# A change to a kernel

A Trainium2 kernel in raw Bass. Each change is traced through the code before it is run; then its result is given, and at the end why.

## The inputs

From the reference program:

~~~python
D_MODEL = 1024
BATCH = 1
SEQ = 512
DEPTH = 2
DEC_BATCH = 8
DEC_SEQ = 1
PAST_LEN = 1024
PAGE_SIZE = 128
N_A_LAYERS = DEPTH // 2
N_B_LAYERS = DEPTH - N_A_LAYERS
A_HEADS = 8
A_DK = D_MODEL // A_HEADS
A_DV = D_MODEL // A_HEADS
CONV_W = 4
CHUNK = 64
A_QKV = 2 * A_HEADS * A_DK + A_HEADS * A_DV
A_IN = A_QKV + A_HEADS * A_DV + 2 * A_HEADS
B_HEADS = 16
B_KV_HEADS = 4
B_HD = D_MODEL // B_HEADS
B_GROUP = B_HEADS // B_KV_HEADS
WINDOW = 128
BLOCK = 128
ROT_DIM = B_HD // 4
ROPE_THETA = 500000.0
D_FF = 2816
N_EXPERTS = 8
TOP_K = 2
D_FF_EXPERT = 1024
N_DENSE = (DEPTH + 1) // 2
N_MOE = DEPTH // 2
EPS = 1e-6
kernel_name = "yoco_gdn_swa_sink_moe_step"
~~~

The reference program's inputs, by name, type and shape:

~~~text
x_prompt: float32 [1, 512, 1024]
x_sample: float32 [8, 1, 1024]
state_conv: float32 [1, 8, 3, 3072]
state_delta: float32 [1, 8, 8, 128, 128]
cache_k_win: float32 [8, 128, 4, 64]
cache_v_win: float32 [8, 128, 4, 64]
a_norm: float32 [1, 1024]
a_w_in: float32 [1, 1024, 4112]
a_conv_w: float32 [1, 4, 3072]
a_A_log: float32 [1, 8]
a_dt_bias: float32 [1, 8]
a_o_norm: float32 [1, 128]
a_w_out: float32 [1, 1024, 1024]
kv_norm: float32 [1024]
w_kv: float32 [1024, 512]
k_norm: float32 [64]
b_norm: float32 [1, 1024]
b_w_q: float32 [1, 1024, 1024]
b_q_norm: float32 [1, 64]
b_sinks: float32 [1, 16]
b_w_o: float32 [1, 1024, 1024]
ffn_norm: float32 [2, 1024]
dense_w_gu: float32 [1, 1024, 5632]
dense_w_down: float32 [1, 2816, 1024]
moe_router: float32 [1, 1024, 8]
moe_router_b: float32 [1, 8]
moe_w_gu: float32 [1, 8, 1024, 2048]
moe_w_down: float32 [1, 8, 1024, 1024]
~~~

## The kernel

This version passes the check below. Parts that the changes do not touch are left out, as marked.

~~~python
from contextlib import ExitStack
import numpy as np
import concourse.bass as bass
from concourse import mybir
F32 = mybir.dt.float32
F32R = mybir.dt.float32r
I32 = mybir.dt.int32
ALU = mybir.AluOpType
ACT = mybir.ActivationFunctionType
AX = mybir.AxisListType.X
ds = bass.ds
D = 1024
KT = D // 128
TP, TS = 512, 8
NT = TP + TS
HALF = NT // 2
AH, DK = 8, 128
NQKV = 3 * AH
C = 128
# ... lines 20 to 31 left out
CI, CONE, CU, CM16, CBO, CROT, CD0, CD1, CRD0, CRD1, CFOLD = (128 * i for i in range(11))
CCOS = 128 * 11
CSIN = CCOS + NT
CMASK = CSIN + NT
# ... lines 36 to 48 left out
def constants():
# ... lines 50 to 52 left out
    t[:, CI:CI + 128] = eye
# ... lines 54 to 109 left out
def shared_buffers(nc, ctx):
    c = Core()
    sb = lambda name, shape, dt=F32: ctx.enter_context(nc.sbuf_tensor(name, shape, dt))
    c.sem = lambda name: ctx.enter_context(nc.semaphore(name))
    c.cst = sb("cst", [128, NCST])
# ... lines 115 to 122 left out
    c.P = ctx.enter_context(nc.psum_tensor("P", [128, 8, 512], F32))
# ... lines 124 to 131 left out
def cols(c, at, n=128):
    return c.cst[:, at:at + n]
# ... lines 134 to 137 left out
def load_chunk(c, sp, number, s, src, wait=True):
# ... lines 139 to 150 left out
def gate_and_up(w, width):
    w = w.rearrange("(k p) (g f) -> p g k f", p=128, g=2)
    return lambda at: tuple(w[:, g, :, ds(at, width)] for g in range(2))
def three_products(nc, out, w_hi, w_lo, x_hi, x_lo, first, last):
    for n, (w, x) in enumerate(((w_hi, x_hi), (w_hi, x_lo), (w_lo, x_hi))):
        for b in range(2):
            ins = nc.tensor.matmul(out[:, b], w, x[:, b * HALF:(b + 1) * HALF],
                                   start=(first and n == 0), stop=(last and n == 2))
    return ins
class Stream:
# ... lines 161 to 166 left out
    def start(self, c, sp, wait=True):
        for j in range(2):
            load_chunk(c, sp, self.base + j, j, self.src(0, j), wait)
    def rest(self, c, sp):
        with sp.Fori(1, self.n // 2) as i:
# ... lines 172 to 180 left out
def over(eng, n, body):
    if n > 1:
        with eng.Fori(0, n - 1) as i:
            body(i, False)
    body(n - 1, True)
def from_first(eng, n, body):
    body(0, True)
    if n > 1:
        with eng.Fori(1, n) as i:
# ... lines 190 to 255 left out
def load_phase(nc, c, io, L, sp_work):
    with ExitStack() as ctx:
# ... lines 258 to 263 left out
        with nc.Block() as block:
            @block.sync
            def _(sp):
                sp.dma_start(c.cst[:], io["constants"]).then_inc(in_c, 16)
# ... lines 268 to 290 left out
            def _(pe):
                ident = cols(c, CI)
# ... lines 293 to 302 left out
                for k in range(KT):
                    ins = pe.transpose(c.P[:, 4, k * TS:(k + 1) * TS], xt[0:TS, 4, k * 128:(k + 1) * 128], cols(c, CI)[0:TS, 0:TS])
                ins.then_inc(turned, 1)
                pe.wait_ge(in_v, 16 * 13)
                pe.transpose(c.P[:, 5, 0:NVEC], rows[0:NVEC, :], cols(c, CI)[0:NVEC, 0:NVEC]).then_inc(turned, 1)
                pe.transpose(c.P[:, 6, 0:96], crow[0:96, :], cols(c, CI)[0:96, 0:96]).then_inc(turned, 1)
                pe.wait_ge(in_s, 16)
                for m in range(NQKV):
# ... lines 311 to 313 left out
                    ins = pe.transpose(c.P[:, m // AH, (m % AH) * 24:(m % AH) * 24 + 24],
                                       srow[:, m * 128:(m + 1) * 128], cols(c, CI)[0:24, 0:24])
# ... lines 316 to 331 left out
def project_in_phase(nc, c, norm, st, sp_next, L):
    sem = lambda s: c.sem(f"in_{s}")
    ready, evacuated, convolved, y_free, own = (sem(s) for s in ("ready", "evacuated", "convolved", "y_free", "own"))
    with nc.Block() as block:
# ... lines 336 to 343 left out
        def _(act):
# ... lines 345 to 360 left out
            with act.Fori(1, NQKV // 4) as i:
# ... lines 362 to 373 left out
        def _(dve):
            nc.vector.memset(L.u[:, :, 0:3], 0.0)
            sw = lambda j: L.conv_w[:, j * NQKV:(j + 1) * NQKV].unsqueeze(2).broadcast_to([128, NQKV, TS])
# ... lines 377 to 384 left out
            with dve.Fori(0, NQKV // 4) as i:
                chain = Chain(dve, own, i * 20 + done)
                for j in range(2):
                    st.split_lo(nc, c, dve, i, j + 1)
                    for m in range(2):
                        g = 2 * j + m
                        u, y = L.u[:, g % 2], L.y[:, g % 2]
                        tile = lambda t: t[:, ds(i * 4 + g, 1)].rearrange("p a t -> p (a t)")
                        w = lambda tap: L.conv_w[:, ds(i * 4 + (tap * NQKV + g), 1)]
# ... lines 394 to 409 left out
def gates_phase(nc, c, io, L):
# ... lines 411 to 417 left out
    with nc.Block() as block:
# ... lines 419 to 429 left out
        def _(pe):
# ... lines 431 to 433 left out
            for n in range(NCH):
                ins = pe.transpose(c.P[:, 2, n * 128:(n + 1) * 128], gb[:, n * C:(n + 1) * C], cols(c, CI))
# ... lines 436 to 454 left out
        def _(dve):
# ... lines 456 to 465 left out
            for w_, row in ((0, 0), (1, 32)):
                step.link(nc.vector.tensor_tensor(
                    L.spread[:, w_ * 64:w_ * 64 + 64].rearrange("p (h b) -> p h b", b=TS),
                    gb[:, TP:NT].unsqueeze(1).broadcast_to([128, AH, TS]),
                    cols(c, CI + row, AH).unsqueeze(2).broadcast_to([128, AH, TS]), ALU.mult))
# ... lines 471 to 478 left out
def edge_phase(nc, c, io, L):
    sem = lambda s: c.sem(f"edge_{s}")
    turned, read, stored = sem("turned"), sem("read"), sem("stored")
    with nc.Block() as block:
# ... lines 483 to 490 left out
        def _(pe):
            for part in range(6):
                for m in range(4):
                    ins = pe.transpose(c.P[0:11, part, m * 128:(m + 1) * 128], L.edge[:, part * 4 + m], cols(c, CI))
# ... lines 495 to 500 left out
def head_norm_phase(nc, c, name, tiles, width, rows_buf, mean=True, split=False, picks=None):
# ... lines 502 to 506 left out
    R = n * per
    rows, inv = rows_buf[0:R, 0], rows_buf[0:R, 1]
    def to_rows(t):
        at = (CTALL if per == 1 else CTWIN) + MAXR - per * t
        return c.cst[:, at:at + R]
    with nc.Block() as block:
        @block.scalar
        def _(act):
# ... lines 515 to 519 left out
            nc.scalar.activation(halves(rows), slot(c, 0)[0:R], ACT.Sqrt, scale=1.0 / width if mean else 1.0,
                                 bias=c.cst[0:R, CEPS:CEPS + 1]).then_inc(root, 1)
# ... lines 522 to 526 left out
        def _(pe):
# ... lines 528 to 534 left out
            for t in range(n):
                if t >= 3:
                    pe.wait_ge(scaled, t - 2)
                if per == 1:
                    pick = c.cst[0:R, CI + t:CI + t + 1].broadcast_to([R, 128])
# ... lines 540 to 545 left out
        def _(dve):
            if per > 1:
                nc.vector.tensor_copy(picks[0:R].rearrange("p (r w) -> p r w", w=width),
                                      c.cst[0:R, CI:CI + R].unsqueeze(2).broadcast_to([R, R, width]))
# ... lines 550 to 582 left out
def delta_phase(nc, c, io, L):
# ... lines 584 to 595 left out
    kc, qc, vc, AT, LM, KD, BV, LT, P1, P1T, X, W, P2, P2T, S = B
    g_c, G_c, b_c, e_tok, e_left, e_last, b_dec = L.small
    def per_head(ap):
        return ap[:].unsqueeze(2).broadcast_to([128, AH, C])
    def both(s):
        return c.P[:, 2 * s:2 * s + 2].rearrange("p b (h x) -> p (b h) x", h=4)
    def for_heads(ap):
        return ap.unsqueeze(1).broadcast_to([128, AH, C])
    ident = cols(c, CI)
# ... lines 605 to 608 left out
    with nc.Block() as block:
# ... lines 610 to 615 left out
        def _(pool):
# ... lines 617 to 619 left out
            with pool.Fori(0, NCH) as n:
                st.begin(pool, "pool", n)
                for name, to, at in (("k", kc, AH), ("v", vc, 2 * AH), ("q", qc, 0)):
                    st.done(nc.gpsimd.tensor_copy(to[:], L.qkv[:, at:at + AH, ds(n * C, C)]), "pool", name)
# ... lines 624 to 636 left out
        def _(pe):
            pe.sem_inc(st.sems["pe"], 1)
            pe.wait_ge(cleared, 1)
            with pe.Fori(0, NCH) as n:
                st.begin(pe, "pe", n)
                st.after(pe, n, dve="g")
                for h in range(AH):
                    ins = pe.matmul(both(0)[:, h], g_c[:, h:h + 1].broadcast_to([128, 128]), cols(c, CU), start=True, stop=True)
# ... lines 645 to 700 left out
        def _(act):
            act.sem_inc(st.sems["act"], 1)
            with act.Fori(0, NCH) as n:
                st.begin(act, "act", n)
                last = both(0)[:, :, C - 1]
# ... lines 706 to 711 left out
                exp(e_last[:], last, "e_last")
                exp(e_tok[:], G_c[:], "e_tok")
                exp(e_left[:], e_left[:], "e_left")
                st.after(act, n, pe="v_tok")
                exp(vc[:], both(0), "e_row")
                st.after(act, n, pool="mask_L")
                exp(LM[:], LM[:], "e_L", scale=-1.0)
                st.after(act, n, pool="mask_attn")
                exp(AT[:], AT[:], "e_attn")
                st.after(act, n, dve="B_T")
                copy(LT, 1, "L_T")
                copy(P2, 2, "B2")
                copy(P2T, 3, "B2_T")
                st.after(act, n, pool="E_T", dve="W")
                copy(P1, 2, "B4")
                copy(P1T, 3, "B4_T")
                copy(P2, 2, "B8")
                copy(P2T, 3, "B8_T")
                copy(P1, 2, "N")
                copy(P1T, 3, "N_T")
                copy(P2, 2, "N2")
                copy(P2T, 3, "N2_T")
                copy(P1, 2, "N4")
                copy(P2T, 1, "v_new")
                st.after(act, n, pe="out")
                st.done(nc.scalar.activation(L.qkv[:, 2 * AH:3 * AH, ds(n * C, C)], both(3), ACT.Copy), "act", "out")
        @block.vector
        def _(dve):
            dve.sem_inc(st.sems["dve"], 1)
            with dve.Fori(0, NCH) as n:
                st.begin(dve, "dve", n)
                def tt(step, to, a, b, op):
                    st.done(nc.vector.tensor_tensor(to, a, b, op), "dve", step)
                for name, to, of in (("g", g_c, L.g_tok), ("G", G_c, L.G_tok), ("beta", b_c, L.b_tok)):
                    st.done(nc.vector.tensor_copy(to[:], of[:, n]), "dve", name)
                st.after(dve, n, pe="decay", dve="G")
                tt("diff", AT[:], both(0), per_head(G_c), ALU.subtract)
                tt("left", e_left[:], both(0)[:, :, C - 1], G_c[:], ALU.subtract)
                st.after(dve, n, pe="k_tok", act="e_left")
                tt("k_dec", KD[:], both(1), per_head(e_left), ALU.mult)
                st.done(nc.vector.scalar_tensor_tensor(b_dec[:], e_tok[:], -1.0, b_c[:], ALU.mult, ALU.mult), "dve", "b_dec")
                st.after(dve, n, pe="v_tok", dve="beta")
                tt("b_v", BV[:], both(2), per_head(b_c), ALU.mult)
                st.after(dve, n, pe="kk", act="e_L")
                tt("L_raw", LM[:], both(3), LM[:], ALU.mult)
                st.after(dve, n, dve="L_raw")
                tt("L", LM[:], LM[:], per_head(b_c), ALU.mult)
                st.after(dve, n, dve="L")
                tt("B", P1[:], LM[:], for_heads(cols(c, CM16)), ALU.mult)
                st.after(dve, n, pe="qk", act="e_attn")
                tt("attn", AT[:], both(0), AT[:], ALU.mult)
                tt("q_dec", qc[:], qc[:], vc[:], ALU.mult)
                st.after(dve, n, pe="L_T")
                tt("B_T", P1T[:], both(1), for_heads(cols(c, CM16)), ALU.mult)
                st.after(dve, n, dve="B_T")
                tt("X", X[:], for_heads(ident), P1T[:], ALU.subtract)
                tt("W", W[:], for_heads(ident), P1[:], ALU.subtract)
                for step in ("B2", "B4", "B8"):
                    st.after(dve, n, pe="X_" + step)
                    tt("X_" + step, X[:], X[:], both(0), ALU.add)
                    st.after(dve, n, pe="W_" + step)
                    tt("W_" + step, W[:], W[:], both(1), ALU.add)
                st.after(dve, n, pe="kS", dve="b_dec")
                tt("R_raw", vc[:], both(1), per_head(b_dec), ALU.mult)
                st.after(dve, n, dve="R_raw")
                tt("R", vc[:], vc[:], BV[:], ALU.add)
                for step, op in (("N", ALU.subtract), ("N2", ALU.add), ("N4", ALU.add)):
                    st.after(dve, n, pe="X_" + step)
                    tt("X_" + step, X[:], X[:], both(0), op)
                st.after(dve, n, pe="out", pool="S_dec")
                tt("S", S[:], P2[:], both(2), ALU.add)
def sample_delta_phase(nc, c, io, L):
    sem = lambda s: c.sem(f"step_{s}")
    arrived, stored, pe_step, own, act_step, masked, outer, updated = (sem(s) for s in
        ("arrived", "stored", "pe_step", "own", "act_step", "masked", "outer", "updated"))
    NP = AH * TS
    S, kq, row = L.s_state, L.s_kq, L.s_row
    sm = lambda i: L.s_small[:, i]
    tok = lambda part: L.qkv[:, part * AH:(part + 1) * AH, TP:NT]
    hb = lambda ap: ap.rearrange("p (h b) -> p h b", b=TS)
    E_G, V_MEM, DELTA, DOT, OUT, PROD = range(6)
    with nc.Block() as block:
        @block.sync
# ... lines 795 to 802 stand in the diff
        @block.scalar
        def _(act):
            nc.scalar.activation(sm(E_G), L.gb_sample[:, 0:NP], ACT.Exp).then_inc(act_step, 1)
        @block.tensor
        def _(pe):
            pe.wait_ge(own, 3)
            pe.matmul(c.P[:, 1, 0:NP], cols(c, CONE), sm(PROD), start=True, stop=True).then_inc(pe_step, 1)
            pe.transpose(c.P[0:NP, 2, 0:128], L.s_k[:], cols(c, CI)).then_inc(pe_step, 1)
            pe.wait_ge(arrived, 16 * AH)
            for p in range(NP):
                ins = pe.matmul(c.P[:, 0, 2 * p:2 * p + 2], S[:, p], kq[:, p], start=True, stop=True)
            ins.then_inc(pe_step, 1)
            pe.wait_ge(own, 7)
            pe.transpose(c.P[0:NP, 3, 0:128], sm(DELTA), cols(c, CI)).then_inc(pe_step, 1)
# ... lines 817 to 823 stand in the diff
            chain = Chain(dve, own)
            chain.link(nc.vector.tensor_copy(kq[:, :, 0].rearrange("p (h b) -> p h b", b=TS), tok(1)))
            chain.link(nc.vector.tensor_copy(kq[:, :, 1].rearrange("p (h b) -> p h b", b=TS), tok(0)))
            nc.vector.tensor_copy(hb(L.s_k[:]), tok(1))
            chain.link(nc.vector.tensor_tensor(hb(sm(PROD)), tok(1), tok(0), ALU.mult))
            dve.wait_ge(pe_step, 3)
            dve.wait_ge(act_step, 1)
            chain.link(nc.vector.tensor_copy(sm(DOT), c.P[:, 1, 0:NP]))
            kqS = c.P[:, 0, 0:2 * NP].rearrange("p (n t) -> p n t", t=2)
            chain.link(nc.vector.tensor_tensor(sm(V_MEM), kqS[:, :, 0], sm(E_G), ALU.mult))
            chain.link(nc.vector.tensor_tensor(hb(sm(DELTA)), tok(2), hb(sm(V_MEM)), ALU.subtract))
            chain.link(nc.vector.tensor_tensor(sm(DELTA), sm(DELTA), L.gb_sample[:, NP:2 * NP], ALU.mult))
            chain.link(nc.vector.tensor_tensor(sm(OUT), kqS[:, :, 1], sm(E_G), ALU.mult))
            chain.link(nc.vector.tensor_tensor(sm(V_MEM), sm(DOT), sm(DELTA), ALU.mult))
            chain.link(nc.vector.tensor_tensor(tok(2), hb(sm(OUT)), hb(sm(V_MEM)), ALU.add))
            chain.link(nc.vector.tensor_copy(row[0:NP, 0, :], c.P[0:NP, 2, 0:128]))
# ... lines 840 to 857 stand in the diff
        @block.sync
        def _(sp):
            st.rest(c, sp)
            sp_next(sp)
        @block.tensor
        def _(pe):
            square_tensor(nc, c, pe, st, ready, evacuated)
        @block.scalar
        def _(act):
            st.split_hi(nc, c, act, 0, 0)
            def body(i, last):
                for j in range(2):
                    if not (last and j == 1):
                        st.split_hi(nc, c, act, i, j + 1)
                    act.wait_ge(ready, i * 4 + (2 * j + 2))
            over(act, st.n // 2, body)
        @block.vector
        def _(dve):
            dve.sem_inc(evacuated, 4)
            st.split_lo(nc, c, dve, 0, 0)
            def body(i, last):
                for j in range(2):
                    if not (last and j == 1):
                        st.split_lo(nc, c, dve, i, j + 1)
                    for m in range(2):
                        g = 2 * j + m
                        dve.wait_ge(ready, i * 4 + (g + 1))
                        hm = halves(c.h[:, i * 4 + g])
                        nc.vector.tensor_tensor(hm, hm, slot(c, g), ALU.add).then_inc(evacuated, 1)
            over(dve, st.n // 2, body)
def gate_up_tensor(nc, c, pe, number, at, ready, gate_read, up_read, j, norm=None):
    pe.wait_ge(c.lo_done, number + 1)
    for m, read in ((0, gate_read), (1, up_read)):
        pe.wait_ge(read, at + 1)
        for k in range(KT):
            if norm and m == 0:
                norm.wait_tile(c, pe, k)
            w = k * 256 + m * 128
            ins = three_products(nc, slot(c, 2 * j + m), c.w_hi[:, j, w:w + 128], c.w_lo[:, j, w:w + 128],
                                 c.x_hi[:, k], c.x_lo[:, k], k == 0, k == KT - 1)
        ins.then_inc(ready, 1)
def dense_phase(nc, c, norm, st_gu, st_down, sp_next, L):
    sem = lambda s: c.sem(f"dense_{s}")
    ready, gate_read, up_read, f_hi_ready, f_ready, down_ready, added = (sem(s) for s in
        ("ready", "gate_read", "up_read", "f_hi_ready", "f_ready", "down_ready", "added"))
    with nc.Block() as block:
        @block.sync
        def _(sp):
            st_gu.rest(c, sp)
            st_down.start(c, sp)
            st_down.rest(c, sp)
            sp_next(sp)
        @block.tensor
        def _(pe):
            def gu(i, first):
                for j in range(2):
                    gate_up_tensor(nc, c, pe, st_gu.number(i, j), i * 2 + j, ready, gate_read, up_read, j,
                                   norm if first and j == 0 else None)
            norm.tensor(c, pe)
            from_first(pe, NFF // 2, gu)
            pe.wait_ge(f_ready, NFF)
            def down(i, last):
                for t in range(2):
                    pe.wait_ge(added, i * 2 + (t + 1))
                    for part in range(2):
                        pe.wait_ge(c.lo_done, i * 4 + (st_down.base + 2 * t + part + 1))
                        for k in range(NFF // 2):
                            f = part * (NFF // 2) + k
                            ins = three_products(nc, slot(c, t), c.w_hi[:, part, k * 128:(k + 1) * 128],
                                                 c.w_lo[:, part, k * 128:(k + 1) * 128], L.f_hi[:, f], L.f_lo[:, f],
                                                 f == 0, f == NFF - 1)
                        ins.then_inc(down_ready, 1)
            over(pe, KT // 2, down)
        @block.scalar
        def _(act):
            act.sem_inc(gate_read, 2)
            norm.scalar(nc, c, act)
            nc.scalar.activation(L.table[:], cols(c, CONE, 1), ACT.Silu)
            def gu(i, last):
                for j in range(2):
                    if last and j == 1:
# ... lines 939 to 945 left out
            over(act, NFF // 2, gu)
            act.wait_ge(ready, 2 * NFF)
            def down(i, last):
                for q in range(4):
                    if not (last and q == 3):
                        st_down.split_hi(nc, c, act, i * 2, q + 1)
                    act.wait_ge(down_ready, i * 4 + (q + 1))
            over(act, KT // 2, down)
        @block.vector
        def _(dve):
# ... lines 956 to 958 left out
            def gu(i, last):
                for j in range(2):
                    if last and j == 1:
# ... lines 962 to 971 left out
            over(dve, NFF // 2, gu)
            def down(i, last):
                for t in range(2):
                    for part in range(2):
                        if not (last and t == 1 and part == 1):
# ... lines 977 to 980 left out
            over(dve, KT // 2, down)
class ExpertStream:
# ... lines 983 to 989 left out
    def load(self, c, sp, v, e, n, wait=True):
# ... lines 991 to 996 left out
    def start(self, c, sp, wait=True):
        for n in range(2):
            self.load(c, sp, 0, 0, n, wait)
    def rest(self, c, sp, rounds):
# ... lines 1001 to 1005 left out
        with sp.Fori(0, rounds) as r:
            with sp.Fori(0, NE - 1) as e:
# ... lines 1008 to 1016 left out
def visits(eng, rounds, body):
    with eng.Fori(0, rounds) as r:
        with eng.Fori(0, NE) as e:
            body(r * NE + e, e)
def moe_phase(nc, c, st, L):
# ... lines 1022 to 1034 left out
    with nc.Block() as block:
# ... lines 1036 to 1039 left out
        def _(pe):
            def gather(v, e):
# ... lines 1042 to 1052 left out
                for t in range(ST):
                    for n, rows in blocks:
                        ins = nc.tensor.matmul(c.P[:, 6, t:t + 1], L.pick_hi[0:rows, n, t * 128:(t + 1) * 128].bitcast(F32),
                                               L.comb[0:rows, n, ds(e, 1)], start=(n == 0), stop=(n == NCH))
                ins.then_inc(slot_gated, 1)
            def visit(v, e):
# ... lines 1059 to 1062 left out
                with pe.Fori(0, NF // 2) as i:
# ... lines 1064 to 1117 left out
        def _(act):
# ... lines 1119 to 1126 left out
            def visit(v, e):
                with act.Fori(0, NF // 2) as i:
# ... lines 1129 to 1148 left out
        def _(dve):
# ... lines 1150 to 1154 left out
            def pick(v):
                nc.vector.tensor_tensor(L.pick_hi[:], cols(c, CIOTA, SLOTS).unsqueeze(1).broadcast_to([128, NCH + 1, SLOTS]),
                                        L.number[:, :, ds(v, 1)].broadcast_to([128, NCH + 1, SLOTS]),
# ... lines 1158 to 1164 left out
            def visit(v, e):
                dve.wait_ge(gates_read, v + 1)
                nc.vector.tensor_copy(L.gate[:], L.next_gate[:]).then_inc(own, 1)
                nc.vector.tensor_tensor(L.diag[:], cols(c, CI).unsqueeze(1).broadcast_to([128, NCH + 1, 128]),
                                        L.number[:, :, ds(v, 1)].broadcast_to([128, NCH + 1, 128]),
                                        ALU.mult).then_inc(diag_ready, 1)
                pick(v + 1)
                with dve.Fori(0, NF // 2) as i:
# ... lines 1173 to 1204 left out
def project_phase(nc, c, name, norm, st, sp_next, out):
    ready, evacuated = c.sem(f"{name}_ready"), c.sem(f"{name}_evacuated")
    with nc.Block() as block:
# ... lines 1208 to 1216 left out
        def _(act):
            act.sem_inc(evacuated, 4)
            norm.scalar(nc, c, act)
            def body(i, last):
                for j in range(2):
                    if not (last and j == 1):
# ... lines 1223 to 1227 left out
            over(act, st.n // 2, body)
        @block.vector
        def _(dve):
            norm.vector(nc, c, dve)
            def body(i, last):
                for j in range(2):
                    if not (last and j == 1):
                        st.split_lo(nc, c, dve, i, j + 1)
            over(dve, st.n // 2, body)
# ... lines 1237 to 1272 left out
def window_phase(nc, c, io, L):
    sem = lambda s: c.sem(f"window_{s}")
    turned, read, stored = sem("turned"), sem("read"), sem("stored")
    row = lambda ap: ap.rearrange("t h d -> t (h d)")
    with nc.Block() as block:
        @block.sync
        def _(sp):
# ... lines 1280 to 1282 left out
            sp.dma_start(L.sinks[:], io["b_sinks"].broadcast_to([128, BH])).then_inc(L.cache_loaded, 16)
            sp.wait_ge(read, 8)
            sp.dma_start(row(io["new_v_win_prompt"][0]), L.v_tok[:, NCH - 1]).then_inc(stored, 16)
            sp.dma_start(row(io["new_k_win_prompt"][0]), L.k_rows[:, 0]).then_inc(stored, 16)
# ... lines 1287 to 1291 left out
        def _(pe):
            ident = cols(c, CI)
# ... lines 1294 to 1323 left out
def attend_phase(nc, c, L):
# ... lines 1325 to 1329 left out
    GQ = BH // BKV
# ... lines 1331 to 1342 left out
    with nc.Block() as block:
        @block.tensor
        def _(pe):
# ... lines 1346 to 1354 left out
            def turn(i):
# ... lines 1356 to 1358 left out
                for g in range(GQ):
                    for k in range(keys(i) // 128):
                        ins = pe.transpose(turned_probs[:, 2 * g + k], probs(i)[:, g, k * 128:(k + 1) * 128], cols(c, CI))
# ... lines 1362 to 1384 left out
        def _(dve):
            def shift(i):
# ... lines 1387 to 1390 left out
                mask = cols(c, CMASK + 256 - keys(i), keys(i)).unsqueeze(1).broadcast_to([128, GQ, keys(i)])
                nc.vector.scalar_tensor_tensor(probs(i), scores(i), HD ** -0.5, mask, ALU.mult, ALU.add).then_inc(shifted, 1)
# ... lines 1393 to 1403 left out
            def divide(i):
# ... lines 1405 to 1407 left out
                nc.vector.tensor_tensor(probs(i), probs(i), stat(i, DEN).unsqueeze(2).broadcast_to([128, GQ, keys(i)]),
# ... lines 1409 to 1446 left out
def sample_attend_phase(nc, c, L):
    sem = lambda s: c.sem(f"one_{s}")
    pe_step, act_step, own = sem("pe_step"), sem("act_step"), sem("own")
    ident = cols(c, CI)
# ... lines 1451 to 1453 left out
    with nc.Block() as block:
        @block.tensor
        def _(pe):
# ... lines 1457 to 1478 left out
            pe.transpose(c.P[:, 0, 128:136], sT2[0:TS], cols(c, CI)[0:TS, 0:TS]).then_inc(pe_step, 1)
# ... lines 1480 to 1545 left out
def route_phase(nc, c, norm, io, L):
# ... lines 1547 to 1553 left out
    per_e = lambda ap: ap.unsqueeze(2).broadcast_to([128, NB, NE])
    with nc.Block() as block:
# ... lines 1556 to 1560 left out
        def _(sp):
            sp.wait_ge(cleared, 1)
            sp.dma_start(w[:, :, 0:NE], io["moe_router"][0].rearrange("(k p) e -> p k e", p=128)).then_inc(loaded, 16)
            sp.dma_start(L.r_bias[:], io["moe_router_b"].broadcast_to([128, NE])).then_inc(loaded, 16)
        @block.tensor
        def _(pe):
# ... lines 1567 to 1570 left out
            for n in range(NCH):
                pe.transpose(c.P[:, 2, n * 128:(n + 1) * 128], L.r_logit[:, n * 128:(n + 1) * 128], cols(c, CI))
            pe.transpose(c.P[0:TS, 3, 0:128], L.r_logit[:, TP:NT], cols(c, CI)).then_inc(pe_step, 1)
            for n in range(NCH + 1):
                at, rows = n * 128, 128 if n < NCH else TS
                for part, x in enumerate((c.x_hi, c.x_lo)):
                    for b in range(2):
                        if n:
                            pe.wait_ge(read, 4 * n + 2 * part + b - 3)
                        for k in range(4):
                            ins = pe.transpose(c.P[0:rows, 4 + 2 * part + b, k * 128:(k + 1) * 128],
                                               x[:, 4 * b + k, at:at + rows].bitcast(F32), cols(c, CI))
# ... lines 1583 to 1608 left out
        def _(dve):
# ... lines 1610 to 1617 left out
            bias = L.r_bias[:].unsqueeze(1)
            tt(lg[:, 0:NCH], c.P[:, 2].rearrange("p (n r) -> p n r", n=NCH)[:, :, 0:NE], bias.broadcast_to([128, NCH, NE]), ALU.add)
            tt(lg[0:TS, NCH], c.P[0:TS, 3, 0:NE], L.r_bias[0:TS], ALU.add)
            number = cols(c, CEXP, NE).unsqueeze(1).broadcast_to([128, NB, NE])
# ... lines 1622 to 1662 left out
def store_phase(nc, c, io, L):
    sem = lambda s: c.sem(f"store_{s}")
    turned, read_a, read_v, stored = sem("turned"), sem("read_act"), sem("read_vector"), sem("stored")
    with nc.Block() as block:
        @block.tensor
        def _(pe):
            for t in range(NCH + 1):
# ... lines 1670 to 1673 left out
                for k in range(KT):
                    ins = pe.transpose(c.P[0:n, 2 * (t % 4) + k // 4, k % 4 * 128:k % 4 * 128 + 128],
                                       c.h[:, k, t * 128:t * 128 + n], cols(c, CI))
# ... lines 1677 to 1697 left out
def decoder_step(nc, io):
    k_p_n = lambda w: w.rearrange("(k p) n -> p k n", p=128)
    wide = lambda w: (lambda i, j: k_p_n(w)[:, :, ds(i * 512 + j * 256, 256)])
# ... lines 1701 to 1705 left out
    s_down = Stream(s_gu.end, 2 * KT, lambda i, j: down[j, :, :, ds(i * 128, 128)])
# ... lines 1707 to 1710 left out
    with ExitStack() as whole:
        c = shared_buffers(nc, whole)
        L = Layer()
# ... lines 1714 to 1716 left out
        nothing = lambda sp: None
        with ExitStack() as layer_a:
# ... lines 1719 to 1742 left out
            with ExitStack() as ctx:
                L.s_state, L.s_kq, L.s_k, L.s_row, L.s_small, L.s_mask = alloc(ctx, s_state=[128, AH * TS, 128], s_kq=[128, AH * TS, 2], s_k=[128, AH * TS],
                      s_row=[128, 2, 128], s_small=[128, 6, AH * TS], s_mask=[128, 2, 512])
# ... lines 1746 to 1827 left out
~~~

## The check

Each version is built for the chip and then run in the instruction-level simulator with its race detector on. The run must end, and the outputs must be finite and agree with the reference within bounds. A version can fail by a data race, a semaphore race, a deadlock, NaN or inf, wrong values, a read of memory that it has not written, or a refusal by the build. The simulator fills memory that was never written with NaN and refuses most reads of bytes that still belong to an earlier tile.

## Change 1, to the kernel above

~~~diff
--- before.py
+++ after.py
@@ -795,8 +795,8 @@
         def _(sp):
             for h in range(AH):
                 sp.dma_start(S[:, h * TS:(h + 1) * TS], io["state_delta"][0, :, h].rearrange("b k v -> k b v")).then_inc(arrived, 16)
-            sp.wait_ge(updated, NP + 8)
             for h in range(AH):
+                sp.wait_ge(updated, (h + 1) * TS + 8)
                 sp.dma_start(io["new_delta_sample"][0, :, h].rearrange("b k v -> k b v"), S[:, h * TS:(h + 1) * TS])\
                     .then_inc(stored, 16)
             sp.wait_ge(stored, 16 * AH)
@@ -817,7 +817,7 @@
             with pe.Fori(0, NP // 8) as i:
                 for j in range(2):
                     pe.wait_ge(masked, i * 2 + (j + 1))
-                    pe.wait_ge(updated, i * 8 + (4 * j + 1))
+                    pe.wait_ge(updated, i * 8 + (4 * j + 4))
                     pe.matmul(c.P[:, 4 + j], row[0:NP, 0, :], L.s_mask[0:NP, j], start=True, stop=True).then_inc(outer, 1)
         @block.vector
         def _(dve):
@@ -840,18 +840,23 @@
             dve.wait_ge(pe_step, 4)
             chain.link(nc.vector.tensor_copy(row[0:NP, 1, :], c.P[0:NP, 3, 0:128]))
             dve.sem_inc(updated, 8)
-            with dve.Fori(0, NP // 8) as i:
-                for j in range(2):
-                    nc.vector.tensor_tensor(L.s_mask[0:NP, j].rearrange("p (n v) -> p n v", n=4),
-                                            row[0:NP, 1, :].unsqueeze(1).broadcast_to([NP, 4, 128]),
-                                            c.cst[0:NP, ds(i * 8 + (CI + 4 * j), 4)].unsqueeze(2).broadcast_to([NP, 4, 128]),
-                                            ALU.mult).then_inc(masked, 1)
+            def mask(i, j):
+                nc.vector.tensor_tensor(L.s_mask[0:NP, j].rearrange("p (n v) -> p n v", n=4),
+                                        row[0:NP, 1, :].unsqueeze(1).broadcast_to([NP, 4, 128]),
+                                        c.cst[0:NP, ds(i * 8 + (CI + 4 * j), 4)].unsqueeze(2).broadcast_to([NP, 4, 128]),
+                                        ALU.mult).then_inc(masked, 1)
+            def update(i, last):
                 for j in range(2):
                     dve.wait_ge(outer, i * 2 + (j + 1))
+                    if not last:
+                        mask(i + 1, j)
                     for q in range(4):
                         p = i * 8 + (4 * j + q)
                         nc.vector.scalar_tensor_tensor(S[:, p], S[:, p], L.s_small[:, E_G, ds(p, 1)],
                                                        c.P[:, 4 + j, q * 128:(q + 1) * 128], ALU.mult, ALU.add).then_inc(updated, 1)
+            for j in range(2):
+                mask(0, j)
+            over(dve, NP // 8, update)
 def add_to_residual_phase(nc, c, name, st, sp_next):
     ready, evacuated = c.sem(f"{name}_ready"), c.sem(f"{name}_evacuated")
     with nc.Block() as block:
~~~

### Trace

1. The diff, hunk by hunk.
 - Sync: the single `sp.wait_ge(updated, NP + 8)` goes, and `sp.wait_ge(updated, (h + 1) * TS + 8)` stands before each store of `S[:, h * TS:(h + 1) * TS]`. It touches `updated`, `S` and `new_delta_sample`.
 - Tensor: the wait on `updated` becomes `i * 8 + (4 * j + 4)` instead of `... + 1`. It guards banks 4 and 5.
 - Vector: the mask build moves into `mask(i, j)`. Both masks of trip 0 come before the loop, mask (i+1, j) comes after the wait on `outer` in trip i, and the loop becomes `over(dve, NP // 8, update)` with a peeled last trip. It touches `L.s_mask`, `masked`, `outer`, `updated`, `S` and banks 4 and 5.

2. Sync stores. Here NP = AH * TS = 64. `dve.sem_inc(updated, 8)` gives the base, and each update adds 1 in the order p = i*8 + 4j + q, that is 0, 1, ..., 63. After update p, `updated` is 9 + p.
 For h = 0 the wait is 16, met by p = 7, and the store reads slots 0 to 7. For h = 3 the wait is 40, met by p = 31, and the store reads 24 to 31. For h = 7 it is 72, met by p = 63, equal to the old NP + 8.
 Can a later update write what a store in flight reads? Updates after the wait for h write p >= (h+1)*8, outside the stored range, and each p is written once. The two sides touch disjoint bytes of each partition.
 The increments are attached to the VectorE instructions. The Trainium skill's PSUM page says engine-attached updates fire on completion, and that VectorE's queue is strict FIFO. So the count stands for completed writes of that head.

3. Is `S` itself loaded before an early store? The tensor queue has `pe.wait_ge(arrived, 16 * AH)`, which asks for all eight loads, before the kqS matmuls. The vector queue waits for `pe_step` 3 behind them, and the updates come later still. A store behind an update is therefore behind every load. The `stored` wait still asks for 16 * 8 from eight stores, and the eight destinations in DRAM differ by h.

4. Tensor wait, first trips. At i = 0 the waits are 4 for j = 0 and 8 for j = 1. The initial 8 meets both, and nothing of this loop is yet in bank 4 or 5. At i = 1 the waits are 12 and 16.
 Updates of trip 0, j = 0 take `updated` from 8 to 12, and j = 1 from 12 to 16. So matmul (1, 0) starts writing bank 4 only after all four reads of that bank in trip 0, and likewise (1, 1) for bank 5.
 A middle trip, i = 4: the waits are 36 and 40. Trip 3 updates p = 24 to 31, with values 33 to 36 for j = 0 and 37 to 40 for j = 1. At i = 7: 60 and 64, and trip 6 ends its halves at 60 and 64.

5. Would the old constant have been enough? Formerly mask (i, j) was issued after all updates of trip i-1, so `masked` implied them. That ordering is gone: mask (i+1, j) now precedes the updates of (i, j). The old +1 would have passed after only the first read of the bank. The new +4 replaces the lost order exactly, as the values in step 4 show.

6. PSUM banks in parallel. While VectorE reads bank 4 for (i, 0), TensorE may run (i, 1) into bank 5, which is another bank. Could TensorE reach bank 4 for (i+1, 0) in that time? It is held at 8(i+1)+4, the last of those four reads. In the other direction, the reads of (i, j) stand behind `dve.wait_ge(outer, i * 2 + (j + 1))`, the completion of that matmul. Both sides of each bank are closed.

7. The mask buffers. Mask (i+1, j) overwrites `L.s_mask[0:NP, j]`, which matmul (i, j) reads. The code is `dve.wait_ge(outer, i * 2 + (j + 1))` and then `mask(i + 1, j)`. Matmuls run in the order (0,0), (0,1), (1,0), ..., and the Trainium skill's TensorE page says they complete in program order, so `outer` = 2i+j+1 means (i, j) is complete and its operand read. Trip 0: `outer` 1 frees half 0 for mask (1, 0), and `outer` 2 frees half 1 for mask (1, 1).
 The two masks before the loop write halves 0 and 1 once, without a previous reader in this loop.

8. `masked` count. Masks issue as (0,0), (0,1), (1,0), (1,1), ..., giving 1, 2, 3, 4. The tensor wait `i * 2 + (j + 1)` asks for 1, 2, 3, 4. At i = 7 it asks for 15 and 16, supplied by trip 6. The peeled trip has `last` true and builds none, so the total is 16, and no mask (8, j) reads past column 63 of the identity.

9. Is there a cycle? VectorE in trip i, j = 1 waits for matmul (i, 1). That needs mask (i, 1), issued in trip i-1 or before the loop, and updates through 8i+8, also from trip i-1. VectorE in trip i+1, j = 0 waits for matmul (i+1, 0), which needs mask (i+1, 0) and the updates of (i, 0), both earlier on the vector queue. TensorE never depends on a vector instruction that stands behind the wait for that same matmul. On the last trip the waits are `outer` 15 and 16, and the tensor loop supplies 16. Sync holds up neither queue inside the loop.

10. Semaphore races. `updated` receives only VectorE's base increment and VectorE's ordered updates; `masked` only VectorE's masks; `outer` only TensorE's matmuls. No clear is added. Each threshold can thus be reached by only one sequence of increments.

11. Peeled trip and indices. `over` runs `Fori(0, 7)` and then `body(7, True)`. There p is a plain integer from 56 to 63, `ds(p, 1)` is in the 64 columns, and `S[:, p]` is in 64 slots. In the loop, `mask(i + 1, j)` forms `(i + 1) * 8 + (CI + 4 * j)`, affine in the loop value; at i = 6 it gives CI + 56 and CI + 60, width 4. The printed code already passes `v + 1` as an index in `pick(v + 1)`; scaling such a sum is new among the printed lines, a small residual risk rather than a fault found.

12. Operands and first reads. The mask's inputs are `row` and `cst`, both in SBUF from partition 0, and the update has one PSUM tensor, so VectorE's rules are kept. `row[0:NP, 1, :]` is written by the linked copy ahead of `mask(0, 0)`. What `Chain.link` waits for is left out, but the copy, the increment by 8 and then the first mask stand next to each other as they did before. Later masks gain neighbours: mask (i+1, j) follows updates that write `S`, and the updates after it read `S`, `s_small` and PSUM, none written by the mask.

13. Weighing. No fault was found in the order, counts or addresses. The riskiest access is matmul (i+1, j) overwriting bank 4 + j once its mask is ready early; `pe.wait_ge(updated, i * 8 + (4 * j + 4))` closes it. The early overwrite of `s_mask` is closed by the wait on `outer` just in front. The forecast is a pass with the same arithmetic as before.

Verdict before the run: it passes the check (chance of passing: 94 in 100).

### Result

The version passed the check.

## Why change 1 passed

A near version failed with a data race:

~~~text
PsumBankConflict: PSUM bank conflict (core 0): PE WRITE(P) and the earlier DVE READ(P) both use PSUM bank 4, partitions 0-31, and nothing orders them: the earlier instruction is DVE instruction #355 and engine PE is only synchronized with DVE instructions through #352.
[cut]
~~~

From that version to this one:

~~~diff
--- before.py
+++ after.py
@@ -818,5 +818,5 @@
                 for j in range(2):
                     pe.wait_ge(masked, i * 2 + (j + 1))
-                    pe.wait_ge(updated, i * 8 + (4 * j + 1))
+                    pe.wait_ge(updated, i * 8 + (4 * j + 4))
                     pe.matmul(c.P[:, 4 + j], row[0:NP, 0, :], L.s_mask[0:NP, j], start=True, stop=True).then_inc(outer, 1)
         @block.vector
~~~

The easiest break was matmul `(i+1, 0)` writing bank 4 while VectorE still reads it for trip i. Each bank is read by four updates of 128 columns, q = 0 to 3. With `updated` starting at 8, the four reads of `(i, 0)` take it from 8i+8 to 8i+12. TensorE's wait in trip i+1, `i * 8 + (4 * j + 4)`, asks for 8i+12: the fourth read is complete.

The near version asked for `4 * j + 1`, that is 8i+9, only the first read. The message says so: PE is synchronized through DVE #352 and the unordered read is #355, three later. These are likely q = 0 and q = 3 of one group on bank 4.

In the kernel before the change, +1 was enough. `mask(i, j)` stood behind every update of trip i-1 on VectorE, so `masked` carried the order. Now `mask(i + 1, j)` is issued ahead of the updates of `(i, j)`, and `masked` no longer does.

The deciding rule is the PSUM page's: two engines on one bank and quadrant must be ordered. The message names that bank conflict.

The trace in hindsight. The forecast was right. Step 5 decided it: the old +1 "would have passed after only the first read of the bank", and the near version's run shows just that, #352 against #355. Step 4 gives the counts: 12 and 16 at i = 1, 60 and 64 at i = 7, all of which recount. Step 12 left open what `Chain.link`, left out, waits for, and step 11 left open the index `(i + 1) * 8 + (CI + 4 * j)`; the pass settles that the build took it and that the checker found the order sufficient. Whether the chip run agrees is not run.

To carry over. When a producer is moved ahead of the reads that its semaphore used to imply, recount every other wait on the same PSUM bank: it must reach the last read of the group, not the first.
